# Two-layer trunk with convolution, recurrent and mLSTM mixers, and gated feed-forward blocks

A Trainium2 kernel in Tile, and a series of changes to it. Each change is traced through the code, then its result is given.

The kernel carries 1024 rows of width 1024 through two layers, in two halves of 512 rows; each layer is a mixer followed by a gated feed-forward block whose products follow a seven-product block scheme. Operands are split into a high and a low F32R part, and `mm3` forms three TensorE products per block in PSUM, while ScalarE and VectorE evacuate and combine them and DMAs park intermediates in DRAM tiles. Python generators interleave the main matmul stream with side work: `run` steps each side generator at its pace, and `drain` finishes it. Tiles come from pools whose tags have fixed slot counts, such as 30 for `u`, 13 for `s` and one for `row`; Tile generates the semaphores from the order in which the code names reads and writes. The weights of the projections and of `phase0` arrive through `Stream`, which hands out `W.src` strictly in list order.

## The inputs

The reference program's inputs, by name, type and shape:

~~~text
x: float32 [1, 1024, 1024]
pre_mix_g: float32 [2, 1024]
post_mix_g: float32 [2, 1024]
pre_ffn_g: float32 [2, 1024]
post_ffn_g: float32 [2, 1024]
ab_w_in: float32 [1, 1024, 2048]
ab_b_in: float32 [1, 2048]
conf_conv_w: float32 [1, 31, 512]
conf_conv_b: float32 [1, 512]
conf_ln_g: float32 [1, 512]
conf_ln_b: float32 [1, 512]
lru_conv_w: float32 [1, 4, 512]
lru_conv_b: float32 [1, 512]
lru_w_a: float32 [1, 8, 64, 64]
lru_b_a: float32 [1, 8, 64]
lru_w_x: float32 [1, 8, 64, 64]
lru_b_x: float32 [1, 8, 64]
lru_lambda: float32 [1, 512]
ab_w_out: float32 [1, 1024, 1024]
ml_w_in: float32 [1, 1024, 3088]
ml_b_in: float32 [1, 3088]
ml_head_g: float32 [1, 1024]
ml_w_out: float32 [1, 1024, 1024]
ffn_w_gate: float32 [2, 1024, 2816]
ffn_w_up: float32 [2, 1024, 2816]
ffn_w_down: float32 [2, 2816, 1024]
~~~

## The kernel

This version passes the check below. Parts that the changes do not touch are left out, as marked.

~~~python
from contextlib import ExitStack
import concourse.bass as bass
import concourse.tile as tile
from concourse import mybir
from concourse.masks import make_identity
from concourse._compat import with_exitstack
F32 = mybir.dt.float32
F32R = mybir.dt.float32r
BF16 = mybir.dt.bfloat16
AF = mybir.ActivationFunctionType
OP = mybir.AluOpType
P = 128
D = 1024
S = 1024
T = 512
NT = 4
KB = 8
EPS = 1e-6
NFF = 22
CK = 31
RK = 4
NEG = -1.0e30
PACE_A = 1.2
PACE_B = 1.2
PACE_M = 1.0
VEC = {}
# ... lines 27 to 32 left out
NV = _n
@with_exitstack
def trunk(ctx: ExitStack, tc: tile.TileContext, x, w_in, w_out, w_gate, w_up, w_down,
          m_in, m_v, m_g, m_out, lru_w, vecs, post_mix, post_ffn, v_bias, out):
    nc = tc.nc
    cp = ctx.enter_context(tc.tile_pool(name="cp", bufs=1))
    wp = ctx.enter_context(tc.tile_pool(name="wp", bufs=4))
    up = ctx.enter_context(tc.tile_pool(name="up", bufs=1))
    sp = ctx.enter_context(tc.tile_pool(name="sp", bufs=2))
    dp = ctx.enter_context(tc.tile_pool(name="dp", bufs=1, space=bass.MemoryType.DRAM))
    pp = ctx.enter_context(tc.tile_pool(name="pp", bufs=4, space=bass.MemoryType.PSUM))
    NU = 30
    NS = 13
    def unit(shape, dt=F32, name="u"):
        return up.tile(shape, dt, tag="u", name=name, bufs=NU)
    def small(shape, name):
        return up.tile(shape, F32, tag="s", name=name, bufs=NS)
    def ps_main(name):
        return pp.tile([P, T], F32, tag="mm", name=name, bufs=4)
    def ps_aux(shape, name):
        return pp.tile(shape, F32, tag="aux", name=name, bufs=4)
    vec = cp.tile([P, NV], F32, tag="vec", name="vec")
    def V(name, i=0, n=1):
        o = VEC[name][0] + i
        return vec[:, o:o + n]
    ident = cp.tile([P, P], F32, tag="ident", name="ident")
    make_identity(nc, ident)
    half = cp.tile([P, 8], F32, tag="half", name="half")
    nc.gpsimd.memset(half, -0.5)
    onesl = cp.tile([P, P], F32, tag="onesl", name="onesl")
    nc.gpsimd.memset(onesl, 1.0 / 512.0)
    mask = cp.tile([P, P], F32, tag="mask", name="mask")
# ... lines 65 to 67 left out
    epsc = cp.tile([P, 1], F32, tag="epsc", name="epsc")
    nc.gpsimd.memset(epsc, EPS)
    def raw_tile(shape, name):
        return wp.tile(shape, F32, tag="raw", name=name, bufs=5)
    def hilo(shape, name):
        return (wp.tile(shape, F32R, tag="hi", name=f"whi{name}", bufs=4),
                wp.tile(shape, F32R, tag="lo", name=f"wlo{name}", bufs=4))
    class Stream:
        def __init__(self):
            self.src = []
            self.done = []
            self.used = 0
        def prep(self):
            i = len(self.done)
            n = self.src[i].shape[-1]
            raw = raw_tile([P, D], f"raw{i}")
            nc.sync.dma_start(raw[:, 0:n], self.src[i])
            hi, lo = hilo([P, D], f"{i}")
            nc.scalar.copy(hi[:, 0:n], raw[:, 0:n])
            nc.vector.tensor_tensor(lo[:, 0:n], raw[:, 0:n], hi[:, 0:n].bitcast(F32),
                                    op=OP.subtract)
            self.done.append((hi, lo))
        def get(self, n, ahead=2):
            r = []
            for _ in range(n):
                while len(self.done) < min(self.used + 1 + ahead, len(self.src)):
                    self.prep()
                r.append(self.done[self.used])
                self.done[self.used] = None
                self.used += 1
            return r
    W = Stream()
    def mm3(ps, l, r, first, last, more=False):
        kw = {"skip_group_check": True} if more else {}
        nc.tensor.matmul(ps, l[0], r[0], start=first, stop=False, **kw)
        nc.tensor.matmul(ps, l[0], r[1], start=False, stop=False, **kw)
        nc.tensor.matmul(ps, l[1], r[0], start=False, stop=last, **kw)
    def split(dst_hi, dst_lo, src):
        nc.scalar.copy(dst_hi, src)
        nc.vector.tensor_tensor(dst_lo, src, dst_hi.bitcast(F32), op=OP.subtract)
    def rstat(src, name, vector=False, junk=None):
        ss = sp.tile([P, 1], F32, tag="ss", name=f"ss{name}", bufs=4)
        if junk is None:
            junk = sp.tile([P, D], BF16, tag="junk", name=f"junk{name}", bufs=1)
# ... lines 112 to 116 left out
        v = sp.tile([P, 1], F32, tag="sv", name=f"sv{name}", bufs=4)
        nc.vector.tensor_scalar(v, ss, 1.0 / D, EPS, op0=OP.mult, op1=OP.add)
        r = sp.tile([P, 1], F32, tag="sr", name=f"sr{name}", bufs=4)
        nc.gpsimd.tensor_tensor(r, v, half[:, 0:1], op=OP.pow)
        return r
    def row(src, name):
        t = sp.tile([P, D + 16], F32, tag="row", name=name, bufs=1)
        n = src.shape[-1]
        nc.sync.dma_start(t[:, 0:n], src.partition_broadcast(P))
        return t[:, 0:n]
    def load_x(src, t, name):
        xt = unit([P, D], F32, name)
        nc.sync.dma_start(xt, src[t * P:(t + 1) * P])
        return xt
    def scaled(xt, name, vector=False):
        xn = unit([P, D], F32, f"xn{name}")
        r = rstat(xt, name, vector, xn)
        if vector:
            nc.vector.tensor_scalar(xn, xt, r, None, op0=OP.mult)
        else:
            nc.scalar.activation(xn, xt, AF.Copy, scale=r)
        return xn
    def to_feature(xn, g, res, name):
        for k in range(KB):
            ps = ps_aux([P, T], f"pt{name}{k}")
            for t in range(NT):
                nc.tensor.transpose(ps[:, t * P:(t + 1) * P], xn[t][:, k * P:(k + 1) * P], ident)
            u = unit([P, 2, T], F32R, f"xT{name}{k}")
            gk = V(*g(k))
            nc.scalar.activation(u[:, 0], ps, AF.Identity, scale=gk)
            nc.vector.scalar_tensor_tensor(u[:, 1], ps, gk, u[:, 0].bitcast(F32), op0=OP.mult,
                                           op1=OP.subtract)
            res.append(u)
            yield
    def prenorm(xs, g, res, name):
        xn = []
        for t in range(NT):
            xn.append(scaled(xs[t], f"{name}{t}", t % 2 == 1))
            yield
        yield from to_feature(xn, g, res, name)
    class Out:
        def __init__(self, name):
            self.name = name
            self.y = None
            self.ready = -1
        def alloc(self):
            if self.y is None:
                self.y = [unit([P, D], F32, f"y{self.name}{t}") for t in range(NT)]
    def sandwich(o, src, dst, g_row, h, g_next, feature, wait=0):
        name = o.name
        gr = row(g_row, f"gr{name}")
        xn = []
        for t in range(NT):
# ... lines 170 to 172 left out
            rows = slice((h * NT + t) * P, (h * NT + t + 1) * P)
            xt = load_x(src, h * NT + t, f"xr{name}{t}")
            r = rstat(y, f"p{name}{t}", t % 2 == 1)
            nc.vector.tensor_tensor(y, y, gr, op=OP.mult)
            yield
            nc.vector.scalar_tensor_tensor(xt, y, r, xt, op0=OP.mult, op1=OP.add)
            nc.sync.dma_start(dst[rows], xt)
            yield
            xn.append(scaled(xt, f"n{name}{t}"))
            yield
        for _ in range(wait):
            yield
        yield from feature(xn, g_next, f"n{name}")
    def into(res):
        return lambda xn, g, name: to_feature(xn, g, res, name)
    def sandwich_last(o, src, dst, gr, h):
        name = o.name
        for t in range(NT):
            while o.ready < t:
                yield
            y = o.y[t]
            rows = slice((h * NT + t) * P, (h * NT + t + 1) * P)
            xt = load_x(src, h * NT + t, f"xr{name}{t}")
            yg = []
            s2 = sp.tile([P, 2], F32, tag="ss2", name=f"ss2{name}{t}", bufs=2)
            for i in range(2):
                c = slice(i * T, (i + 1) * T)
                junk = sp.tile([P, D], BF16, tag="junk", name=f"junk{name}{t}{i}", bufs=1)
                nc.scalar.activation(junk[:, 0:T], y[:, c], AF.Square, scale=1.0 / 32.0,
                                     accum_out=s2[:, i:i + 1])
                yg.append(small([P, T], f"yg{name}{t}{i}"))
                nc.vector.tensor_tensor(yg[i], y[:, c], gr[:, c], op=OP.mult)
            v = sp.tile([P, 1], F32, tag="sv", name=f"sv{name}{t}", bufs=4)
            nc.vector.tensor_scalar(v, s2[:, 0:1], s2[:, 1:2], EPS, op0=OP.add, op1=OP.add)
            r = sp.tile([P, 1], F32, tag="sr", name=f"sr{name}{t}", bufs=4)
            nc.gpsimd.tensor_tensor(r, v, half[:, 0:1], op=OP.pow)
            for i in range(2):
                c = slice(i * T, (i + 1) * T)
                nc.vector.scalar_tensor_tensor(xt[:, c], yg[i], r, xt[:, c], op0=OP.mult,
                                               op1=OP.add)
                nc.sync.dma_start(dst[rows, c], xt[:, c])
            yield
    def in_block(xT, name):
        (w,) = W.get(1)
        ps = ps_main(f"pi{name}")
        for k in range(KB):
            mm3(ps, (w[0][:, k * P:(k + 1) * P], w[1][:, k * P:(k + 1) * P]),
                (xT[k][:, 0], xT[k][:, 1]), k == 0, k == KB - 1)
        return ps
    def accum_out(o, st, b0, b1, first, last, name, by_t=False):
        np_ = (b1 - b0) // 2
        o.alloc()
# ... lines 225 to 246 left out
    def src_out(a, chunk):
        b0, b1 = chunk
        W.src += [a[dh, p] for dh in range(2) for p in range(b0 // 2, b1 // 2)]
    class Project:
        def __init__(self, yT, o, chunks):
            self.yT = yT
            self.o = o
            self.chunks = chunks
            self.us = {}
        def prep(self, i):
            for b in range(*self.chunks[i]):
                if b not in self.us:
                    u = unit([P, 2, T], F32R, f"ys{self.o.name}{b}")
                    split(u[:, 0], u[:, 1], self.yT[b])
                    self.us[b] = u
        def st(self, b, t):
            u = self.us[b]
            return (u[:, 0, t * P:(t + 1) * P], u[:, 1, t * P:(t + 1) * P])
        def run(self, before_last=None):
            self.prep(0)
            for i, c in enumerate(self.chunks):
                last = i == len(self.chunks) - 1
                if last and before_last is not None:
                    before_last()
                self.prep(i)
                yield from accum_out(self.o, self.st, *c, i == 0, last, f"{self.o.name}{c[0]}")
    HP = NFF // 2
    TT = nc.vector.tensor_tensor
    class Ffn:
        def __init__(self, l):
            self.l = l
            self.xa = []
            self.ops = {n: [] for n in ("s2", "s3", "s1", "a22", "s4")}
            self.d_x = dp.tile([KB, P, T], F32, tag=f"fx{l}", name=f"fx{l}")
            self.d_p = dp.tile([HP, 2, P, T], F32, tag=f"fp{l}", name=f"fp{l}")
            self.d_s = {n: dp.tile([HP, P, T], F32, tag=f"f{n}{l}", name=f"f{n}{l}")
                        for n in ("a11", "a12", "a22", "s1", "s2", "s3", "s4")}
            self.d_t = {n: dp.tile([HP, P, T], F32, tag=f"f{n}{l}", name=f"f{n}{l}")
                        for n in ("t1", "t2", "t3", "t4")}
        def feature_a(self, xn, g, name):
            for k in range(KB):
                ps = ps_aux([P, T], f"pt{name}{k}")
                for t in range(NT):
                    nc.tensor.transpose(ps[:, t * P:(t + 1) * P], xn[t][:, k * P:(k + 1) * P], ident)
                u = unit([P, 2, T], F32R, f"xT{name}{k}")
                gk = V(*g(k))
                nc.scalar.activation(u[:, 0], ps, AF.Identity, scale=gk)
                f = small([P, T], f"xf{name}{k}")
                nc.scalar.activation(f, ps, AF.Identity, scale=gk)
                nc.sync.dma_start(self.d_x[k], f)
                nc.vector.scalar_tensor_tensor(u[:, 1], ps, gk, u[:, 0].bitcast(F32), op0=OP.mult,
                                               op1=OP.subtract)
                self.xa.append(u)
                yield
        def feature_b(self, xn, g, name):
            for k in range(KB // 2):
                b, a = [], []
                for i in (k, k + KB // 2):
                    ps = ps_aux([P, T], f"pt{name}{i}")
                    for t in range(NT):
                        nc.tensor.transpose(ps[:, t * P:(t + 1) * P], xn[t][:, i * P:(i + 1) * P],
                                            ident)
                    f = small([P, T], f"xb{name}{i}")
                    nc.scalar.activation(f, ps, AF.Identity, scale=V(*g(i)))
                    b.append(f)
                    f = small([P, T], f"xa{name}{i}")
                    nc.sync.dma_start(f, self.d_x[i])
                    a.append(f)
                yield
                s1 = small([P, T], f"xs{name}{k}")
                TT(s1, b[0], b[1], op=OP.add)
                TT(b[0], a[0], b[0], op=OP.subtract)
                TT(a[0], s1, a[0], op=OP.subtract)
                TT(a[1], a[1], a[0], op=OP.subtract)
                yield
                for n, f in (("s2", a[0]), ("s3", b[0]), ("s1", s1), ("a22", b[1]), ("s4", a[1])):
                    u = unit([P, 2, T], F32R, f"x{n}{name}{k}")
                    split(u[:, 0], u[:, 1], f)
                    self.ops[n].append(u)
                yield
        def product(self, ps, w, x, first):
            for k in range(KB // 2):
                mm3(ps, (w[0][:, k * P:(k + 1) * P], w[1][:, k * P:(k + 1) * P]),
                    (x[k][:, 0], x[k][:, 1]), first and k == 0, k == KB // 2 - 1, not first)
        def phase0(self, ms):
            l = self.l
            for m in ms:
                ws = W.get(2)
                ps = []
                for i in range(2):
                    p = ps_main(f"p1{l}{m}{i}")
                    self.product(p, (ws[i][0][:, 0:T], ws[i][1][:, 0:T]), self.xa[:4], True)
                    f = small([P, T], f"p1f{l}{m}{i}")
                    nc.scalar.copy(f, p)
                    nc.sync.dma_start(self.d_p[m, i], f)
                    ps.append(p)
                    yield 2.8
                for i in range(2):
                    self.product(ps[i], (ws[i][0][:, T:], ws[i][1][:, T:]), self.xa[4:], False)
                    if i == 0:
                        sg = small([P, T], f"sg{l}{m}")
                        nc.scalar.activation(sg, ps[0], AF.Silu)
                    else:
                        TT(sg, ps[1], sg, op=OP.mult)
                        nc.sync.dma_start(self.d_s["a11"][m], sg)
                    yield 2.8
        def prep1(self, m, kind):
# ... lines 354 to 358 left out
            nc.sync.dma_start(ri, src[l, m])
            nc.sync.dma_start(rj, src[l, m + HP])
            t23 = unit([P, 2, T], F32, f"t23{name}")
            t14 = unit([P, 2, T], F32, f"t14{name}")
            sub = nc.gpsimd.tensor_tensor
            sub(t14[:, 0], rj[:, 0:T], ri[:, 0:T], op=OP.subtract)
# ... lines 365 to 377 left out
        def phase1(self, ms):
            l = self.l
            todo = [(m, kind) for m in ms for kind in range(2)]
            w = self.prep1(*todo[0])
            for n, (m, kind) in enumerate(todo):
                name = f"{l}{m}{kind}"
                w_next = self.prep1(*todo[n + 1]) if n + 1 < len(todo) else None
                u2 = small([P, T], f"u2{name}")
                nc.sync.dma_start(u2, self.d_p[m, kind])
                a = ps_main(f"pa{name}")
                self.product(a, w["t2"], self.ops["s2"], True)
                TT(u2, a, u2, op=OP.add)
                yield 2.8
                b = ps_main(f"pb{name}")
                self.product(b, w["t3"], self.ops["s3"], True)
                u3 = small([P, T], f"u3{name}")
                TT(u3, b, u2, op=OP.add)
                yield 2.8
                c = ps_main(f"pc{name}")
                self.product(c, w["t1"], self.ops["s1"], True)
                TT(u3, c, u3, op=OP.add)
                if kind == 0:
                    nc.scalar.activation(u3, u3, AF.Silu)
                else:
                    TT(u3, u3, g22, op=OP.mult)
                    nc.sync.dma_start(self.d_s["a22"][m], u3)
                yield 2.8
                self.product(b, w["t4"], self.ops["a22"], False)
                c21 = small([P, T], f"c21{name}")
                TT(c21, b, u2, op=OP.add)
                if kind == 0:
                    nc.scalar.activation(c21, c21, AF.Silu)
                else:
                    TT(c21, c21, g21, op=OP.mult)
                yield 2.8
                self.product(c, w["b22"], self.ops["s4"], False)
                TT(u2, c, u2, op=OP.add)
                if kind == 0:
                    nc.scalar.activation(u2, u2, AF.Silu)
                    g12, g21, g22 = u2, c21, u3
                else:
                    TT(u2, u2, g12, op=OP.mult)
                    self.sums(m, u2, c21, u3)
                yield 2.8
                w = w_next
# ... lines 423 to 437 left out
        def quarter(self, i, dh, m):
            f = i * HP + m
            return w_down[self.l, dh, f // 2][:, (f % 2) * T:(f % 2 + 1) * T]
# ... lines 441 to 460 left out
        def prep2(self, x, w, m, deep):
# ... lines 462 to 468 left out
            if deep:
                hi = unit([P, 2, T], F32R, f"dhi{name}")
                lo = unit([P, 2, T], F32R, f"dlo{name}")
            else:
                hi, lo = hilo([P, 2, T], "d" + name)
            split(hi, lo, raw)
            return hi, lo
        def down(self, ps, x, w, first, by_t=False):
            def mm(m, t, h):
                hi, lo = h
                c = slice(t * P, (t + 1) * P)
                mm3(ps[t], (hi[:, 0, c], lo[:, 0, c]), (hi[:, 1], lo[:, 1]), first and m == 0,
                    m == HP - 1, not first)
            if by_t:
                hs = [self.prep2(x, w, m, m >= 4) for m in range(HP)]
                for t in range(NT):
                    for m in range(HP):
                        mm(m, t, hs[m])
                    yield t
                return
            for m in range(HP):
                h = self.prep2(x, w, m, False)
                for t in range(NT):
                    mm(m, t, h)
                yield None
        def phase2(self, oa, ob, by_t=False):
            l = self.l
            oa.alloc()
            ob.alloc()
            lo, hi = slice(0, T), slice(T, 2 * T)
            ya, yb = oa.y, ob.y
            for _ in self.down_sums():
                pass
            a = [ps_main(f"d1{l}{t}") for t in range(NT)]
            for _ in self.down(a, "a11", (0, 0), True):
                yield 2.8
            u2 = [small([P, T], f"v2{l}{t}") for t in range(NT)]
            for t in range(NT):
                nc.scalar.copy(u2[t], a[t])
            b = [ps_aux([P, T], f"d6{l}{t}") for t in range(NT)]
            for _ in self.down(b, "s2", "t2", True):
                yield 2.8
            for t in range(NT):
                TT(u2[t], b[t], u2[t], op=OP.add)
            for _ in self.down(a, "a12", (1, 0), False):
                yield 2.8
            for t in range(NT):
                nc.scalar.copy(ya[t][:, lo], a[t])
            b = [ps_aux([P, T], f"d5{l}{t}") for t in range(NT)]
            for _ in self.down(b, "s1", "t1", True):
                yield 2.8
            for t in range(NT):
                nc.scalar.copy(yb[t][:, hi], b[t])
            for _ in self.down(b, "s4", (1, 1), False):
                yield 2.8
            for t in range(NT):
                TT(ya[t][:, hi], b[t], u2[t], op=OP.add)
                oa.ready = t
            a = [ps_main(f"d7{l}{t}") for t in range(NT)]
            for _ in self.down(a, "s3", "t3", True):
                yield 2.8
            for t in range(NT):
                TT(yb[t][:, hi], a[t], yb[t][:, hi], op=OP.add)
                TT(yb[t][:, hi], yb[t][:, hi], u2[t], op=OP.add)
            for t in self.down(a, "a22", "t4", False, by_t):
                if t is not None:
                    TT(yb[t][:, lo], a[t], u2[t], op=OP.add)
                    ob.ready = t
                yield 7.7 if by_t else 2.8
            if not by_t:
                for t in range(NT):
                    TT(yb[t][:, lo], a[t], u2[t], op=OP.add)
                    ob.ready = t
    lw = cp.tile([P, 8, P], F32, tag="lw", name="lw")
    n8 = cp.tile([P, 4], F32, tag="n8", name="n8")
    p8 = cp.tile([P, 4], F32, tag="p8", name="p8")
    cy = cp.tile([P, 4, CK - 1], F32, tag="cy", name="cy")
    cr = cp.tile([P, 4, RK - 1], F32, tag="cr", name="cr")
    chs = cp.tile([P, 4], F32, tag="chs", name="chs")
    def log1p_exp(dst, e, shape, pool_tag):
        q = sp.tile(shape, F32, tag=pool_tag + "q", name=pool_tag + "q", bufs=1)
        z = sp.tile(shape, F32, tag=pool_tag + "z", name=pool_tag + "z", bufs=1)
        nc.vector.tensor_scalar(q, e, 2.0, None, op0=OP.add)
        nc.vector.reciprocal(q, q)
        nc.vector.tensor_tensor(q, e, q, op=OP.mult)
        nc.vector.tensor_tensor(z, q, q, op=OP.mult)
        nc.vector.tensor_scalar(dst, z, 1.0 / 15, 1.0 / 13, op0=OP.mult, op1=OP.add)
        for n in (11, 9, 7, 5, 3, 1):
            nc.vector.tensor_tensor(dst, dst, z, op=OP.mult)
            nc.vector.tensor_scalar(dst, dst, 1.0 / n, None, op0=OP.add)
        nc.vector.scalar_tensor_tensor(dst, q, 2.0, dst, op0=OP.mult, op1=OP.mult)
    def lru_consts():
        nc.sync.dma_start(lw, lru_w)
        nc.vector.tensor_scalar(kb8, V("ml_b", 4, 4), 0.125, None, op0=OP.mult)
        lam = V("lam", 0, 4)
        e = sp.tile([P, 4], F32, tag="lce", name="lce", bufs=1)
        m = sp.tile([P, 4], F32, tag="lcm", name="lcm", bufs=1)
# ... lines 566 to 572 left out
    d_g = [dp.tile([4, P, T], F32, tag=f"dg{h}", name=f"dg{h}") for h in range(2)]
    IN0 = [4, 0, 12, 5, 1, 13, 14, 15, 6, 2, 7, 3, 8, 9, 10, 11]
    class Mix0:
        def __init__(self, h):
            self.h = h
            self.rec = {}
            self.pairs = {}
            self.sig = {}
            self.y = {}
            self.gel = {}
            self.yT = {}
    def pair(m, what, j, n):
        if j % 2 == 0:
            m.pairs[what] = unit([P, 2, 516], F32, f"{what}{m.h}{j}")
        return m.pairs[what][:, j % 2, 0:n]
    def in0(m, xT):
        h = m.h
        for b in IN0:
            ps = in_block(xT, f"a{h}_{b}")
            bias = V("ab_b", b)
            if b >= 12:
                j = b - 12
                r = pair(m, "rec", j, RK - 1 + T)
                if h == 0:
                    nc.gpsimd.memset(r[:, 0:RK - 1], 0.0)
                else:
                    nc.vector.tensor_copy(r[:, 0:RK - 1], cr[:, j])
                nc.scalar.activation(r[:, RK - 1:], ps, AF.Identity, bias=bias)
                if h == 0:
                    nc.vector.tensor_copy(cr[:, j], r[:, T:T + RK - 1])
                m.rec[j] = r
            elif b >= 8:
                g = small([P, T], f"gel{h}{b}")
                nc.scalar.activation(g, ps, AF.Gelu_apprx_tanh, bias=bias)
                nc.sync.dma_start(d_g[h][b - 8], g)
                m.gel[b - 8] = True
            elif b >= 4:
                g = small([P, T], f"sig{h}{b}")
                nc.scalar.activation(g, ps, AF.Sigmoid, bias=bias)
                m.sig[b - 4] = g
            else:
                y = small([P, CK - 1 + T], f"cy{h}{b}")
                if h == 0:
                    nc.gpsimd.memset(y[:, 0:CK - 1], 0.0)
                else:
                    nc.vector.tensor_copy(y[:, 0:CK - 1], cy[:, b])
                nc.vector.scalar_tensor_tensor(y[:, CK - 1:], ps, bias, m.sig.pop(b), op0=OP.add,
                                               op1=OP.mult)
                if h == 0:
                    nc.vector.tensor_copy(cy[:, b], y[:, T:T + CK - 1])
                m.y[b] = y
            yield 5.2
    def conv(dst, src, wname, j, n, bias):
        w0 = j * n
        nc.scalar.activation(dst, src[:, 0:T], AF.Identity, scale=V(wname, w0), bias=bias)
        yield
        for k in range(1, n):
            nc.vector.scalar_tensor_tensor(dst, src[:, k:k + T], V(wname, w0 + k), dst,
                                           op0=OP.mult, op1=OP.add)
            if k % 3 == 0:
                yield
        yield
    def lru(m, j, res):
# ... lines 636 to 639 left out
        for i in range(2):
            ps = ps_aux([P, T], f"pg{h}{j}{i}")
            yield
            nc.tensor.matmul(ps, lw[:, i * 4 + j], xr, start=True, stop=True)
            s = small([P, T], f"sg{h}{j}{i}")
            nc.scalar.activation(s, ps, AF.Sigmoid, bias=V(("b_a", "b_x")[i], j))
            g.append(s)
        yield
        r, i = g
        nc.vector.tensor_tensor(i, i, xr, op=OP.mult)
        yield
        a = small([P, T], f"a{h}{j}")
        tt = xr
        nc.scalar.activation(a, r, AF.Exp, scale=n8[:, j:j + 1])
        nc.scalar.activation(tt, r, AF.Tanh, scale=p8[:, j:j + 1])
        yield
        nc.scalar.activation(r, a, AF.Square)
        yield
        nc.vector.scalar_tensor_tensor(tt, r, 1.0, tt, op0=OP.add, op1=OP.mult)
        nc.scalar.activation(tt, tt, AF.Sqrt)
        yield
        nc.vector.tensor_tensor(i, i, tt, op=OP.mult)
        yield
        r = pair(m, "res", j, T)
        nc.vector.tensor_tensor_scan(r, a, i, chs[:, j:j + 1] if h else 0.0, op0=OP.mult,
                                     op1=OP.add)
        if h == 0:
            nc.vector.tensor_copy(chs[:, j:j + 1], r[:, T - 1:T])
        yield
        res[j] = r
    def conformer(m):
        h = m.h
        acc = {}
        todo = list(range(4))
        live = []
        while todo or live:
            while todo and len(live) < 2 and todo[0] in m.y:
                j = todo.pop(0)
                acc[j] = pair(m, "acc", j, T)
                live.append(conv(acc[j], m.y.pop(j), "conv_w", j, CK, V("conv_b", j)))
            for g in list(live):
                if next(g, 0) == 0:
                    live.remove(g)
                yield
            if not live:
                yield
        q = [unit([P, 2, T], F32, f"lnq{h}{i}") for i in range(2)]
        sq = [q[j // 2][:, j % 2] for j in range(4)]
        def mean(src, tmp, name):
            pm = ps_aux([P, T], name)
            nc.vector.tensor_tensor(tmp[0], src[0], src[1], op=OP.add)
            nc.vector.tensor_tensor(tmp[2], src[2], src[3], op=OP.add)
            nc.vector.tensor_tensor(tmp[0], tmp[0], tmp[2], op=OP.add)
            nc.tensor.matmul(pm, onesl, tmp[0], start=True, stop=True)
            return pm
        pm = mean(acc, sq, f"pm{h}")
# ... lines 696 to 711 left out
    def lrus(m):
        res = {}
        for j in range(4):
            while j not in m.rec:
                yield
            yield from lru(m, j, res)
        for j in range(4):
            while j not in m.gel:
                yield
            g = small([P, T], f"gl{m.h}{j}")
            nc.sync.dma_start(g, d_g[m.h][j])
            nc.vector.tensor_tensor(res[j], res[j], g, op=OP.mult)
            m.yT[4 + j] = res[j]
            yield
    def mixer0(m):
        if m.h == 0:
            lru_consts()
        gens = [lrus(m), conformer(m)]
        while gens:
            for g in list(gens):
                if next(g, 0) == 0:
                    gens.remove(g)
                yield
    m01 = cp.tile([8, T], F32, tag="m01", name="m01")
    nc.gpsimd.memset(m01, 1.0)
    nc.gpsimd.memset(m01.rearrange("p (c j) -> p c j", j=P)[:, :, 0:1], 0.0)
    cst = cp.tile([P, 4, 2, 129], F32, tag="cst", name="cst")
    nc.gpsimd.memset(cst, 0.0)
    mst = cp.tile([8, 1], F32, tag="mst", name="mst")
    nc.gpsimd.memset(mst, 0.0)
    kb8 = cp.tile([P, 4], F32, tag="kb8", name="kb8")
    d_a = [dp.tile([8, T], F32, tag=f"da{h}", name=f"da{h}") for h in range(2)]
    d_o = [dp.tile([8, P, T], F32, tag=f"do{h}", name=f"do{h}") for h in range(2)]
    d_v = [dp.tile([NT, P, 8, 129], F32, tag=f"dv{h}", name=f"dv{h}") for h in range(2)]
    d_qk = [dp.tile([8, P, T], F32, tag=f"dqk{h}", name=f"dqk{h}") for h in range(2)]
    d_w = [dp.tile([8, T], F32, tag=f"dw{h}", name=f"dw{h}") for h in range(2)]
    class Mix1:
        def __init__(self, h):
            self.h = h
            self.o = 0
            self.gates = None
            self.yT = None
            self.pairs = {}
    VG = ((0, 3, 384), (3, 3, 384), (6, 2, 272))
    def in1(m, xT):
        h = m.h
        v = [unit([P, 8, 129], F32, f"v{h}{t}") for t in range(NT)]
        gi = sp.tile([P, NT, 40], F32, tag="gi", name=f"gi{h}", bufs=1)
        gf = sp.tile([P, NT, 8], F32, tag="gf", name=f"gf{h}", bufs=1)
# ... lines 761 to 805 left out
    def mlstm(m):
# ... lines 807 to 810 left out
        e = sp.tile([P, NT, 8], F32, tag="ge", name=f"ge{h}", bufs=1)
        l = sp.tile([P, NT, 8], F32, tag="gl", name=f"gl{h}", bufs=1)
# ... lines 813 to 848 left out
        for c in range(NT):
# ... lines 850 to 862 left out
            cem = sp.tile([P, 40], F32, tag="cem", name=f"cem{h}{c}", bufs=2)
# ... lines 864 to 901 left out
            den = sp.tile([P, 8], F32, tag="den", name=f"den{h}{c}", bufs=2)
            for i in range(4):
                pn = ps_aux([P, 2, 129], f"pn{h}{c}{i}")
                if not begin:
                    nc.tensor.matmul(pn, qi[:, i], cst[:, i], start=True, stop=False)
                for s in range(2):
                    nc.tensor.matmul(pn[:, s], pr[:, 2 * i + s], vt[:, 2 * i + s], start=begin,
# ... lines 909 to 912 left out
            if not (h == 1 and c == NT - 1):
                for i in range(4):
                    pu = ps_aux([P, 2, 129], f"pu{h}{c}{i}")
                    kwp = kw[:, 2 * i:2 * i + 2].rearrange("p a b -> p (a b)")
                    nc.tensor.matmul(pu, kwp, vt[:, 2 * i:2 * i + 2], start=True, stop=True)
                    for s in range(2):
                        rr = slice(s * 64, (s + 1) * 64)
# ... lines 920 to 923 left out
            ss = sp.tile([P, 8], F32, tag="hss", name=f"hss{h}{c}", bufs=2)
            for hd in range(8):
                junk = sp.tile([P, P], BF16, tag="junkh", name=f"jh{h}{c}{hd}", bufs=1)
# ... lines 927 to 933 left out
            rr = sp.tile([P, 8], F32, tag="hrr", name=f"hrr{h}{c}", bufs=2)
# ... lines 935 to 937 left out
            yield
            oc = unit([P, 8, P], F32, f"oc{h}{c}")
            nc.sync.dma_start(oc, d_o[h][:, :, cs].rearrange("a p j -> p a j"))
            if c == 0:
                m.yT = [pair(m, "myT", i, T) for i in range(8)]
            yield
            for g in range(2):
# ... lines 945 to 949 left out
                    nc.vector.scalar_tensor_tensor(m.yT[hd][:, cs], ph[:, i],
                                                   V("head_g", hd), oc[:, hd], op0=OP.mult,
                                                   op1=OP.mult)
                yield
    def src_proj(a, chunks):
        for c in chunks:
            src_out(a, c)
    def src_ffn(l, ms):
        for m in ms:
            W.src += [w_gate[l, m], w_up[l, m]]
    def src_in1():
        W.src += [m_g[p] for p in range(4)]
        W.src += [m_v[g, p] for g in (1, 0) for p in range(4)]
        W.src += [m_in[b] for b in range(16)]
    CUT = 12
    OUT0 = ((4, 8), (0, 4))
    OUT1 = ((0, 4), (4, 8))
    EARLY = range(0, 7)
    LATE = range(7, HP)
    W.src += [w_in[b] for b in IN0] + [w_in[b] for b in IN0[:CUT]]
    src_proj(w_out, OUT0)
    W.src += [w_in[b] for b in IN0[CUT:]]
    src_ffn(0, EARLY)
    src_proj(w_out, OUT0)
    src_ffn(0, LATE)
    src_in1()
    src_in1()
    o_part = W.src[-8:]
    del W.src[-8:]
    src_proj(m_out, OUT1)
    W.src += o_part
    src_ffn(1, EARLY)
    src_proj(m_out, OUT1)
    src_ffn(1, LATE)
    x1 = dp.tile([S, D], F32, tag="x1", name="x1")
    x2 = dp.tile([S, D], F32, tag="x2", name="x2")
    x3 = dp.tile([S, D], F32, tag="x3", name="x3")
    sides = []
    def start(gen, pace):
        s = [gen, pace, 0.0]
        sides.append(s)
        return s
    def step(cost):
        for s in list(sides):
            s[2] += cost * s[1]
            while s[2] >= 1.0:
                s[2] -= 1.0
                if next(s[0], 0) == 0:
                    sides.remove(s)
                    break
    def until(s, cond):
        while s in sides and not cond():
            if next(s[0], 0) == 0:
                sides.remove(s)
    def drain(s):
        if s in sides:
            sides.remove(s)
            for _ in s[0]:
                pass
    def run(gen, n=None):
        for i, cost in enumerate(gen):
            step(cost)
            if n is not None and i + 1 == n:
                return
    def gm(l):
        return lambda k: ("g_mix", 8 * l + k)
    def gf(l):
        return lambda k: ("g_ffn", 8 * l + k)
    xa, xb, xma, xmb = ([] for _ in range(4))
    xs = [load_x(x, t, f"x0{t}") for t in range(NT)]
    nc.sync.dma_start(vec, vecs)
    for _ in prenorm(xs, gm(0), xa, "a0"):
        pass
    def second():
        xs = [load_x(x, NT + t, f"x1{t}") for t in range(NT)]
        yield from prenorm(xs, gm(0), xb, "b0")
    f0, f1 = Ffn(0), Ffn(1)
    ma, mb = Mix0(0), Mix0(1)
    nb_ = start(second(), 0.5)
    sa = start(mixer0(ma), PACE_A)
    run(in0(ma, xa))
    drain(nb_)
    gb = in0(mb, xb)
    run(gb, CUT)
    until(sa, lambda: all(4 + j in ma.yT for j in range(4)))
    oa = Out("oA")
    ga = start(sandwich(oa, x, x1, post_mix[0:1], 0, gf(0), f0.feature_a), 1.2)
    run(Project(ma.yT, oa, OUT0).run(lambda: drain(sa)))
    sb = start(mixer0(mb), PACE_B)
    run(gb)
    drain(ga)
    run(f0.phase0(EARLY))
    drain(sb)
    ob = Out("oB")
    gb = start(sandwich(ob, x, x1, post_mix[0:1], 1, gf(0), f0.feature_b), 1.0)
    run(Project(mb.yT, ob, OUT0).run())
    run(f0.phase0(LATE))
    drain(gb)
    run(f0.phase1(range(HP)))
    fa, fb = Out("fA"), Out("fB")
    ga = start(sandwich(fa, x1, x2, post_ffn[0:1], 0, gm(1), into(xma), 8), 1.0)
    run(f0.phase2(fa, fb))
    drain(ga)
    gb = start(sandwich(fb, x1, x2, post_ffn[0:1], 1, gm(1), into(xmb), 8), 1.0)
    na, nb = Mix1(0), Mix1(1)
    run(in1(na, xma))
    drain(gb)
    sa = start(mlstm(na), PACE_M)
    gb = in1(nb, xmb)
    run(gb, 32)
    drain(sa)
    pa = Out("pA")
    ga = start(sandwich(pa, x2, x3, post_mix[1:2], 0, gf(1), f1.feature_a), 1.2)
    run(Project(na.yT, pa, OUT1).run())
    run(gb)
    drain(ga)
    sb = start(mlstm(nb), PACE_M)
    run(f1.phase0(EARLY))
    drain(sb)
    pb = Out("pB")
    gb = start(sandwich(pb, x2, x3, post_mix[1:2], 1, gf(1), f1.feature_b), 1.0)
    run(Project(nb.yT, pb, OUT1).run())
    run(f1.phase0(LATE))
    drain(gb)
    run(f1.phase1(range(HP)))
    ea, eb = Out("eA"), Out("eB")
    gr = row(post_ffn[1:2], "grE")
    ga = start(sandwich_last(ea, x3, out, gr, 0), 0.2)
    gb = start(sandwich_last(eb, x3, out, gr, 1), 1.0)
    run(f1.phase2(ea, eb, True))
    drain(ga)
    drain(gb)
    assert W.used == len(W.src)
def _layout(i):
    import numpy as np
    def a(n):
        return np.asarray(i[n])
    def blocks(w):
        d, f = w.shape
        return np.ascontiguousarray(
            w.reshape(d // P, P, f // P, P).transpose(2, 1, 0, 3).reshape(f // P, P, d))
    def pairs(w):
        e, f = w.shape
        return np.ascontiguousarray(
            w.reshape(e // (2 * P), 2, P, f // T, T).transpose(3, 0, 2, 1, 4)
            .reshape(f // T, e // (2 * P), P, 2 * T))
    def cols(v):
        return v.reshape(-1, P).T
    def taps(w):
        return w.T.reshape(4, P, -1).transpose(1, 0, 2).reshape(P, -1)
    ml = a("ml_w_in")[0]
    mlb = a("ml_b_in")[0]
    def kpairs(w):
        n = w.shape[1]
        return np.ascontiguousarray(w.reshape(4, 2, P, n).transpose(0, 2, 1, 3).reshape(4, P, 2 * n))
# ... lines 1105 to 1120 left out
    return {
# ... lines 1122 to 1133 left out
        "post_mix": a("post_mix_g"),
        "post_ffn": a("post_ffn_g"),
        "v_bias": np.concatenate([mlb[1024:2048], mlb[3072:3088]]).reshape(1, 1040),
    }
_INS = ["x", "w_in", "w_out", "w_gate", "w_up", "w_down", "m_in", "m_v", "m_g", "m_out", "lru_w", "vecs",
        "post_mix", "post_ffn", "v_bias"]
def kernel(**inputs):
# ... lines 1141 to 1146 left out
    for name in _INS:
        arrays[f"in_{name}"] = lay[name]
        args.append(nc.dram_tensor(f"in_{name}", lay[name].shape, F32, kind="ExternalInput").ap())
    args.append(nc.dram_tensor("out_0", (S, D), F32, kind="ExternalOutput").ap())
# ... lines 1151 to 1155 left out
~~~

## The check

Each version is built for the chip and then run in the instruction-level simulator with its race detector on. The run must end, and the outputs must be finite and agree with the reference within bounds. A version can fail by a data race (a PSUM bank conflict among them), a semaphore race, a deadlock, NaN or inf, wrong values, a read of memory that it has not written, or a refusal by the build. The simulator fills memory that was never written with NaN and refuses most reads of bytes that still belong to an earlier tile. Tile gives a tile its slot at its first write; tiles of one tag take their slots in the order in which the code first writes them, while other ready work may be reordered; a deadlock over slots is found when the kernel is built.

## Change 1, to the kernel above

~~~diff
--- before.py
+++ after.py
@@ -519,10 +519,8 @@
                 yield 2.8
             for t in range(NT):
                 nc.scalar.copy(yb[t][:, hi], b[t])
-            for _ in self.down(b, "s4", (1, 1), False):
-                yield 2.8
-            for t in range(NT):
-                TT(ya[t][:, hi], b[t], u2[t], op=OP.add)
+                TT(ya[t][:, hi], b[t], ya[t][:, hi], op=OP.add)
+                TT(ya[t][:, hi], ya[t][:, hi], u2[t], op=OP.add)
                 oa.ready = t
             a = [ps_main(f"d7{l}{t}") for t in range(NT)]
             for _ in self.down(a, "s3", "t3", True):
~~~

The change removes the `s4` product with quarter `(1, 1)` from `phase2` and forms `ya[t][:, hi]` from `b[t]`, its own contents and `u2[t]`, in the loop that copies `b[t]` to `yb[t][:, hi]`. Two things are to be checked: whether `ya[t][:, hi]` has been written before the first `TT` reads it, and whether the new sum equals the block that the `s4` product completed.

`oa.alloc()` only names the four units of `ya`. The first write to them in `phase2` is `nc.scalar.copy(ya[t][:, lo], a[t])`, and `lo` is `slice(0, T)`, columns 0 to 511. Columns 512 to 1023 used to be written first by `TT(ya[t][:, hi], b[t], u2[t], op=OP.add)`. The new `TT(ya[t][:, hi], b[t], ya[t][:, hi], op=OP.add)` takes them as an input, and nothing has written them. Tag `u` passes 30 slots from tile to tile; `prep1` alone names `t23` and `t14` in 22 calls per layer. At `t = 0` for `fA` the `TT` therefore reads bytes that still belong to an earlier unit, which the simulator refuses.

At that point `b[t]` holds only the product of `"s1"` and `"t1"`. The removed `down` call added the product of `"s4"` and quarter `(1, 1)` to the same banks, and no line now supplies it. That second fault would give wrong values, on a chip too, but outputs are compared only after a run ends, and this run stops at the read.

Verdict: it reads memory that it has not written, or goes out of bounds.

Result: the version read memory that it had not written, or went out of bounds.

~~~text
RuntimeError: Attempt to read data for sbuf tensor yfA0_6083 (id: 884) accessed memory that's potentially conflicting with
  - xs1noB2_3532 (line 47, id: 525)
~~~

## Change 2, to the kernel above

~~~diff
--- before.py
+++ after.py
@@ -602,10 +602,9 @@
                     nc.vector.tensor_copy(cr[:, j], r[:, T:T + RK - 1])
                 m.rec[j] = r
             elif b >= 8:
-                g = small([P, T], f"gel{h}{b}")
+                g = pair(m, "gel", b - 8, T)
                 nc.scalar.activation(g, ps, AF.Gelu_apprx_tanh, bias=bias)
-                nc.sync.dma_start(d_g[h][b - 8], g)
-                m.gel[b - 8] = True
+                m.gel[b - 8] = g
             elif b >= 4:
                 g = small([P, T], f"sig{h}{b}")
                 nc.scalar.activation(g, ps, AF.Sigmoid, bias=bias)
@@ -660,7 +659,6 @@
         yield
         nc.vector.tensor_tensor(i, i, tt, op=OP.mult)
         yield
-        r = pair(m, "res", j, T)
         nc.vector.tensor_tensor_scan(r, a, i, chs[:, j:j + 1] if h else 0.0, op0=OP.mult,
                                      op1=OP.add)
         if h == 0:
~~~

The change keeps each Gelu result of `in0` in a `pair` tile recorded in `m.gel`, without the store to `d_g`, and lets the scan in `lru` write over `r`. Two things are to be checked: whether the `NS` slots of tag `s` suffice while each `r` lives on through `res` and `m.yT`, and whether every `d_g` block that `lrus` loads has been written.

Tag `s` has 13 slots. Inside one half, `lru` at `j = 3` has three kept `r` tiles, two `sg` tiles, `a` and `xr` (counted here although its definition is left out), which is seven; `in0` adds one `sig` and up to four `cy`, so 12. Chunk `(4, 8)` stands first in `OUT0`, so `prep(0)` of `Project` splits the four kept tiles before `mixer0(mb)` starts. The last reader of the old `r` is `nc.vector.scalar_tensor_tensor(tt, r, 1.0, tt, op0=OP.add, op1=OP.mult)`, ahead of the scan. On the printed lines the slots suffice, and overwriting `r` loses nothing.

`d_g` had one writer, `nc.sync.dma_start(d_g[h][b - 8], g)`, and the diff deletes it. `lrus` is unchanged. Its `while j not in m.gel` ends as soon as `in0` has set `m.gel[b - 8] = g`, but the value stored there is read by nobody.

After the loop, `nc.sync.dma_start(g, d_g[m.h][j])` loads a 128 by 512 block of DRAM that no instruction has written. The simulator fills that block with NaN, and the following multiply would carry it into `res[j]` and `m.yT[4 + j]`.

Verdict: it produces NaN or inf.

Result: the version produced NaN or inf.

~~~text
NonfiniteError: dg0_95 has 65536 nan elements, 100%
~~~

## Change 3, to the kernel above

~~~diff
--- before.py
+++ after.py
@@ -962,10 +962,10 @@
         W.src += [m_v[g, p] for g in (1, 0) for p in range(4)]
         W.src += [m_in[b] for b in range(16)]
     CUT = 12
+    EARLY = range(0, HP - 1)
+    LATE = range(HP - 1, HP)
     OUT0 = ((4, 8), (0, 4))
     OUT1 = ((0, 4), (4, 8))
-    EARLY = range(0, 7)
-    LATE = range(7, HP)
     W.src += [w_in[b] for b in IN0] + [w_in[b] for b in IN0[:CUT]]
     src_proj(w_out, OUT0)
     W.src += [w_in[b] for b in IN0[CUT:]]
~~~

The change moves the definitions of `EARLY` and `LATE` up and shifts their boundary, so that `EARLY` covers ten values of `m` and `LATE` one. Two things are to be checked: whether the order of `W.src` still matches the order of the `W.get` calls, and whether tags `u` and `s` always have a slot that can be released as `phase0` interleaves with `mixer0` and `sandwich`.

`EARLY` and `LATE` are used in two kinds of places: `src_ffn(l, ms)`, which appends two sources per `m`, and `phase0(ms)`, which calls `W.get(2)` per `m`. For each layer `EARLY` now appends 20 sources ahead of the second `src_proj`, and `LATE` appends 2 after it. The calls run `phase0(EARLY)`, then `Project` of the second half, then `phase0(LATE)`, taking 20 sources, that projection's 8, and 2. `HP` is defined above the moved lines, and both ranges together cover 0 to 10 once. The order matches.

`phase0` names no tile of tag `u`; it only reads the eight units of `xa`, complete after `drain(ga)`. From tag `s` it takes two `p1f` and one `sg` per `m`. Each `p1f` is freed by its store to `d_p`, and each `sg` by its store to `d_s["a11"]`, needing no further `u` or `s` tile. Wherever the boundary puts these tiles between those of `mixer0` or `sandwich`, their slots come back. The release of the `xa` units depends on the matmuls of `m = 10`, which ask for no `u` slot but whose banks empty into `s` tiles. Eight `xa`, four `xn` and 15 operand units take 27 of the 30 `u` slots, so no `k` of `feature_b` before the last can wait for `xa`, and the last holds five of the 13 `s` slots. No circle forms.

Verdict: it passes the check.

Result: the version passed the check.

## Change 4, to the kernel above

~~~diff
--- before.py
+++ after.py
@@ -185,8 +185,9 @@
         yield from feature(xn, g_next, f"n{name}")
     def into(res):
         return lambda xn, g, name: to_feature(xn, g, res, name)
-    def sandwich_last(o, src, dst, gr, h):
+    def sandwich_last(o, src, dst, g_row, h):
         name = o.name
+        gr = row(g_row, f"gr{name}")
         for t in range(NT):
             while o.ready < t:
                 yield
@@ -1073,9 +1074,8 @@
     drain(gb)
     run(f1.phase1(range(HP)))
     ea, eb = Out("eA"), Out("eB")
-    gr = row(post_ffn[1:2], "grE")
-    ga = start(sandwich_last(ea, x3, out, gr, 0), 0.2)
-    gb = start(sandwich_last(eb, x3, out, gr, 1), 1.0)
+    ga = start(sandwich_last(ea, x3, out, post_ffn[1:2], 0), 0.2)
+    gb = start(sandwich_last(eb, x3, out, post_ffn[1:2], 1), 1.0)
     run(f1.phase2(ea, eb, True))
     drain(ga)
     drain(gb)
~~~

The change has each `sandwich_last` generator load its own `gr` through `row`, where one tile loaded beforehand served both. Two things are to be checked: whether the single slot of tag `row` can pass between the two `gr` tiles in the order in which the interleaved generators write and read them, and whether each `gr[:, c]` holds the same values of `post_ffn[1:2]` as before.

`row` draws from tag `row` with `bufs=1`, and each generator now calls it at its first resumption. The first yield of `phase2` costs 2.8: `ga` gains 0.56 and stays put, while `gb` gains 2.8 and resumes. The `gr` of `eb` is thus written first and takes the only slot. On the next yield `ga` reaches 1.12, and the `gr` of `ea` queues behind it.

The slot is freed only after the eight `yg` multiplies of `eb`. `oa.ready` reaches 3 before the `"s3"` product, whose 11 yields give `ga` about six resumptions, so all four `t` of `ea` are named before any of `eb`. In tag `s` the eight `yg` tiles of `ea` therefore come first, and each needs the `gr` of `ea`. The `yg` of `eb` cannot be written before them, so the slot never returns. Likewise the four `sr` tiles of `ea` fill that tag's four slots until updates that read `yg`, and the first `sr` of `eb` waits for a fifth.

Both `gr` tiles load `post_ffn[1:2]`, so their values would agree; the circle is closed regardless.

Verdict: it deadlocks.

Result: the version deadlocked.

~~~text
DeadlockException: Deadlock detected!
Tile greA_15499 (needed by I-15500, InstDMACopy from kernel.py::125) is waiting for a slot of tag 'row' of pool 'sp' (bufs=1); all of that tag's slots are held by greB_15478.
Tile sreB0_16961 (needed by I-16962, InstTensorTensor from kernel.py::209) is waiting for a slot of tag 'sr' of pool 'sp' (bufs=4); all of that tag's slots are held by sreA0_16576, sreA1_16633, sreA2_16671, sreA3_16728.
If the tiles on a line above must be live at the same time, raise bufs= for their tag or give some of them another tag.
  line 1151, in kernel: with _tile.TileContext(nc, schedule_with_timeline_sim=True) as tc:
~~~

## Change 5, to the kernel above

~~~diff
--- before.py
+++ after.py
@@ -299,9 +299,18 @@
                 self.xa.append(u)
                 yield
         def feature_b(self, xn, g, name):
+            def cast(n, k, f):
+                u = unit([P, 2, T], F32R, f"x{n}{name}{k}")
+                split(u[:, 0], u[:, 1], f)
+                self.ops[n].append(u)
+            later = []
             for k in range(KB // 2):
-                b, a = [], []
-                for i in (k, k + KB // 2):
+                keep = unit([P, 2, T], F32, f"xk{name}{k}")
+                b = [small([P, T], f"xb{name}{k}"), keep[:, 0]]
+                a = [small([P, T], f"xa{name}{k}"), keep[:, 1]]
+                for j in range(2):
+                    i = k + j * (KB // 2)
+                    nc.sync.dma_start(a[j], self.d_x[i])
                     ps = ps_aux([P, T], f"pt{name}{i}")
                     for t in range(NT):
                         nc.tensor.transpose(ps[:, t * P:(t + 1) * P], xn[t][:, i * P:(i + 1) * P],
~~~

The change gives `feature_b` a `cast` helper and a `later` list, starts `b` and `a` each with a `small` tile and half of a new `keep` unit, and loads `d_x` into `a[j]` before the transposes. Two things are to be checked: whether tags `u` and `s` have slots for the tiles now live, and whether `b[0]` and `b[1]` are written before `TT` reads them.

Per `k` the diff names one `keep` unit beside the five operand units, and in tag `s` `b[0]`, `a[0]`, the four `f` tiles of the loop and `s1`, seven of 13. The four `f` tiles are only written now, so nothing holds them. In tag `u`, four `xn`, one `keep` and finally 20 operand units make 25 of 30, once the matmuls of `phase0` release `xa`; those matmuls ask for no `u` slot. The slots suffice.

The rest of the loop body is unchanged, so `b.append(f)` puts each evacuated block behind the two entries already in the list. After both passes the activations have written `b[2]` and `b[3]`. The new `nc.sync.dma_start(a[j], self.d_x[i])` fills `a[0]` and `a[1]`, but no line fills `b[0]` or `b[1]`.

`TT(s1, b[0], b[1], op=OP.add)` is the first access to either. Its first operand, the small tile `b[0]`, lies in a recycled slot of tag `s` whose bytes still belong to an earlier tile, and the read is refused. `b[1]`, which is `keep[:, 0]`, is equally unwritten, but it is the second operand of the same instruction.

Verdict: it reads memory that it has not written, or goes out of bounds.

Result: the version read memory that it had not written, or went out of bounds.

~~~text
RuntimeError: Attempt to read data for sbuf tensor xbnoB0_3384 (id: 497) accessed memory that's potentially conflicting with
  - p1f061_2919 (line 49, id: 414)
~~~
